# A change to a kernel

A Trainium2 kernel in Tile for eight cores. Each change is traced through the code before it is run; then its result is given, and at the end why.

## The inputs

From the reference program:

~~~python
D_MODEL = 1024
BATCH = 1
SEQ = 256
DEPTH = 2
DN_HEADS = 8
DN_DK = 128
DN_DV = 128
DN_CONV = 4
DN_CHUNK = 64
SB_HEADS = 8
SB_DH = 64
SB_BLOCK = 128
D_FF = 3584
N_EXPERTS = 8
TOP_K = 2
MOE_BLOCK = 128
EPS = 1e-6
N_DENSE = (DEPTH + 1) // 2
N_MOE = DEPTH // 2
N_BRANCH = 2
DN_QK = DN_HEADS * DN_DK
DN_V = DN_HEADS * DN_DV
SB_W = SB_HEADS * SB_DH
_WIDTHS = (2 * DN_QK + DN_V, DN_V, DN_HEADS, DN_HEADS, SB_W, SB_W, SB_W, N_BRANCH * D_MODEL)
IN_COLS = sum(_WIDTHS)
SPLIT_AT = tuple(int(s) for s in np.cumsum(_WIDTHS)[:-1])
kernel_name = "hybrid_deltanet_stickbreaking_moe_adaln"
_drawn_inputs = setup_float32
def setup_float32(seed: int = 0) -> dict:
    key = jax.random.key(0)
    ks = jax.random.split(key, 26)
    f32 = jnp.float32
    def nrm(k, shape, scale):
        return jax.random.normal(k, shape, f32) * scale
    L = DEPTH
    dt = jnp.exp(jax.random.uniform(ks[9], (L, DN_HEADS), f32, math.log(1e-3), math.log(1e-1)))
    return {
        "x": nrm(ks[0], (BATCH, SEQ, D_MODEL), 1.0),
        "c": nrm(ks[1], (BATCH, D_MODEL), 1.0),
        "ada_w": nrm(ks[2], (L, D_MODEL, 6 * D_MODEL), 0.5 * D_MODEL ** -0.5),
        "ada_b": nrm(ks[3], (L, 6 * D_MODEL), 0.02),
        "norm_mix": 1.0 + nrm(ks[4], (L, D_MODEL), 0.05),
        "norm_ffn": 1.0 + nrm(ks[5], (L, D_MODEL), 0.05),
        "w_in": nrm(ks[6], (L, D_MODEL, IN_COLS), D_MODEL ** -0.5),
        "conv_w": nrm(ks[7], (L, DN_CONV, 2 * DN_QK + DN_V), DN_CONV ** -0.5),
        "dn_a_log": jnp.log(jax.random.uniform(ks[8], (L, DN_HEADS), f32, 1.0, 16.0)),
        "dn_dt_bias": dt + jnp.log(-jnp.expm1(-dt)),
        "dn_out_norm": 1.0 + nrm(ks[10], (L, DN_DV), 0.05),
        "w_up_dn": nrm(ks[11], (L, DN_V, D_MODEL), DN_V ** -0.5),
        "w_up_sb": nrm(ks[12], (L, SB_W, D_MODEL), SB_W ** -0.5),
        "w_out": nrm(ks[13], (L, D_MODEL, D_MODEL), D_MODEL ** -0.5),
        "ffn_w1": nrm(ks[14], (N_DENSE, D_MODEL, D_FF), D_MODEL ** -0.5),
        "ffn_w3": nrm(ks[15], (N_DENSE, D_MODEL, D_FF), D_MODEL ** -0.5),
        "ffn_w2": nrm(ks[16], (N_DENSE, D_FF, D_MODEL), D_FF ** -0.5),
        "router_w": nrm(ks[17], (N_MOE, D_MODEL, N_EXPERTS), D_MODEL ** -0.5),
        "router_b": nrm(ks[18], (N_MOE, N_EXPERTS), 0.01),
        "moe_w1": nrm(ks[19], (N_MOE, N_EXPERTS, D_MODEL, D_FF), D_MODEL ** -0.5),
        "moe_w3": nrm(ks[20], (N_MOE, N_EXPERTS, D_MODEL, D_FF), D_MODEL ** -0.5),
        "moe_w2": nrm(ks[21], (N_MOE, N_EXPERTS, D_FF, D_MODEL), D_FF ** -0.5),
        "final_norm": 1.0 + nrm(ks[22], (D_MODEL,), 0.05),
    }
def setup_float32(seed=0):
    import zlib
    import numpy as np
    out = dict(_drawn_inputs(seed))
    spreads = {}
    factors = {'norm_mix': 2.989, 'dn_out_norm': 5.083, 'router_b': 32.734, 'norm_ffn': 4.529}
    for name, (base, spread) in spreads.items():
        noise = np.random.default_rng([zlib.crc32(name.encode()), seed]).standard_normal(out[name].shape)
        drawn = base * np.exp(spread * noise) if base else spread * noise
        out[name] = __import__('jax').numpy.asarray(drawn.astype(out[name].dtype))
    for name, factor in factors.items():
        out[name] = (out[name] * factor).astype(out[name].dtype)
    return out
def setup_inputs():
    return {k: jnp.asarray(v).astype(jnp.bfloat16) for k, v in setup_float32(0).items()}
~~~

## The kernel

This version passes the check below. Parts that the changes do not touch are left out, as marked.

~~~python
import numpy as np
import concourse.bass as bass
from concourse import mybir
ALL = ("core_a", "core_b", "hbm")
F32 = mybir.dt.float32
F16 = mybir.dt.float16
BF = mybir.dt.bfloat16
ALU = mybir.AluOpType
AF = mybir.ActivationFunctionType
AX = mybir.AxisListType
GROUPS = [list(range(8))]
EPS = 1e-6
LN_SET = "natural_log_exp_and_others"
SILU_SET = "silu_and_others"
NW = 962
C_K, C_Q, C_V, C_SV, C_BA, C_SQ, C_Z, C_GD, C_GS = 0, 128, 256, 384, 448, 450, 578, 706, 834
def input_shard_spec():
    return {
        "c": (None, ALL),
        "ada_w": (None, ALL, None),
        "norm_ffn": (None, ALL),
        "final_norm": (ALL,),
# ... lines 23 to 53 left out
N_TAB = 15
def kernel(tc, ins, outs):
    nc = tc.nc
    table = nc.inline_tensor(_tables())
    DEP = lambda cls: mybir.DependencyInfo(cls, mybir.DependencyReason.DATA)
    NOSYNC, SYNC = mybir.DependencyClass.NoSync, mybir.DependencyClass.Sync
    sb = tc.sbuf_pool(name="sb", bufs=1)
    sbw = tc.sbuf_pool(name="sbw", bufs=1)
    bigp = tc.sbuf_pool(name="big", bufs=1)
    psp = tc.psum_pool(name="psp", bufs=1)
    with sb as sb, sbw as sbw, bigp as big, psp as psp, tc.manual_schedule(engines={mybir.EngineType.SP}):
        rot = {"banks": list(range(8)), "i": 0}
        def bank(b, dt=F32):
            return psp.tile([128, 512 if dt == F32 else 1024], dt, name=f"ps{b}", tag=f"ps{b}")
        def ps(dt=F32):
            rot["i"] += 1
            return bank(rot["banks"][rot["i"] % len(rot["banks"])], dt)
        def S(shape, dt, name, tag=None):
            return sb.tile(shape, dt, name=name, tag=tag or name)
        CH = 8192
        A0, A1 = 14 * CH, 20 * CH
        reg = {"next": A0, "off": {}, "on": True}
        SZ = {F32: 4, F16: 2, BF: 2}
        def WO(shape, dt, name, tag=None, bufs=1):
            return sbw.tile(shape, dt, name=name, tag=tag or name, bufs=bufs)
        def RX(shape, name):
            t = sbw.tile([128, 8 * 258], F16, name=name, tag="rx", bufs=3)
            return t[0:shape[0], 0:8 * shape[2]].rearrange("p (r f) -> p r f", r=8)
        def W(shape, dt, name, bufs=1):
            if not reg["on"]:
                return WO(shape, dt, name)
            if name == "X" and name not in reg["off"]:
                reg["off"]["X"] = reg["next"]
                reg["next"] += 3072
            if name not in reg["off"]:
                size = (int(np.prod(shape[1:])) * SZ[dt] + 31) // 32 * 32
                reg["off"][name] = reg["next"]
                reg["next"] += size * bufs
                assert reg["next"] <= A1, (name, reg["next"] - A1)
            return big.tile(shape, dt, name=name, tag="A_" + name, offset=reg["off"][name], bufs=bufs)
        phase = {"pre": None, "insts": []}
        def act_phase(set_name):
            pre = nc.scalar.preload_act_table_set(set_name)
            for i in phase["insts"]:
                tc.add_manual_dep(pre.ins, i.ins.name, DEP(NOSYNC), reason="table order")
            phase["pre"], phase["insts"] = pre, []
        def act(out, in_, func, **kw):
            i = nc.scalar.activation(out, in_, func, **kw)
            if phase["pre"] is not None:
                tc.add_manual_dep(i.ins, phase["pre"].ins.name, DEP(NOSYNC), reason="table order")
            phase["insts"].append(i)
            return i
        act_phase(LN_SET)
        def bt(shape, dt, name, off):
            return big.tile(shape, dt, name=name, offset=off)
        w_in = [big.tile([128, 8, NW], BF, name=f"w_in{l}", tag="w_in", offset=12 * CH, bufs=1) for l in range(1)]
# ... lines 110 to 112 left out
        ada = [bt([128, 6144], BF, "ada0", 9 * CH), bt([128, 6144], BF, "ada1", 9 * CH + 12288)]
        def ld(out, in_, gate=None):
            i = nc.sync.dma_start(out=out, in_=in_)
            if gate is not None:
                tc.add_manual_dep(i.ins, gate.ins.name, DEP(SYNC), reason="paced load")
            return i
        tab = S([128, N_TAB, 128], F16, "tab")
        tsrc = table[:].rearrange("p (n f) -> p n f", f=128)
# ... lines 121 to 124 left out
        xf = big.tile([128, 2, 1024], BF, name="xf", offset=A0)
        reg["next"] += 4096
        ld(xf[:], ins["x"][0].rearrange("(t p) d -> p t d", p=128))
        pid = nc.partition_id()
        V_AB, V_CW, V_NM, V_NF, V_FN, V_ON = 0, 12, 36, 38, 40, 41
        NV = 43
# ... lines 131 to 144 left out
        def w_in_dmas(l, gate=None):
            src = ins["w_in"][l].rearrange("(k p) c -> p k c", p=128)
            if l:
                w_in.append(big.tile([128, 8, NW], BF, name=f"w_in{l}", tag="w_in", offset=12 * CH, bufs=1))
            t = w_in[l]
            wb = S([128, 8, 16], BF, f"wba{l}", "wba")
            o, h = pid * 128, pid * 64
            seq = [(C_K, 128, o + 1024), None, (C_SV, 64, h + 4112 + 1024), (C_Q, 128, o), (C_V, 128, o + 2048),
                   (C_SQ, 64, h + 4112), (C_SQ + 64, 64, h + 4112 + 512), (C_Z, 128, o + 3072),
                   (C_GD, 128, o + 5648), (C_GS, 128, o + 6672)]
            def one(e):
                def go(gate=None):
                    if e is None:
                        ld(wb[:], src[:, :, 4096:4112], gate)
                        nc.gpsimd.tensor_copy(t[:, :, C_BA:C_BA + 2], wb[:].rearrange("p k (a h) -> p k a h", a=2)[:, :, :, bass.ds(pid, 1)].rearrange("p k a h -> p k (a h)"))
                    else:
                        ld(t[:, :, e[0]:e[0] + e[1]], src[:, :, bass.ds(e[2], e[1])], gate)
                return go
            return [one(e) for e in seq]
        wud, wus, wo = [], [], []
        def up_dmas(l):
            def a(gate=None):
                t = S([128, 8, 128], BF, f"wud{l}", "wud")
                ld(t[:], ins["w_up_dn"][l].rearrange("(k p) c -> p k c", p=128), gate)
                wud.append(t)
            def b(gate=None):
                t = S([64, 8, 128], BF, f"wus{l}", "wus")
                ld(t[:], ins["w_up_sb"][l].rearrange("(k p) c -> p k c", p=64), gate)
                wus.append(t)
            def c(gate=None):
                t = S([128, 8, 128], BF, f"wo{l}", "wo")
                ld(t[:], ins["w_out"][l].rearrange("(k p) c -> p k c", p=128), gate)
                wo.append(t)
            return [b, a, c]
        m1, m3, m2 = [], [], []
        def moe_dmas():
            r = []
            for i in range(7):
                for j, (lst, nm) in enumerate(((m1, "moe_w1"), (m3, "moe_w3"))):
                    for h in range(2):
                        def go(gate=None, i=i, j=j, lst=lst, nm=nm, h=h):
                            if h == 0:
                                lst.append(bt([128, 8, 512], BF, f"{nm}_{i}", (2 * i + j) * CH))
                            ld(lst[i][:, 4 * h:4 * h + 4, :], ins[nm][0, 0].rearrange("(k p) c -> p k c", p=128)[:, 4 * h:4 * h + 4, i * 512:(i + 1) * 512], gate)
                        r.append(go)
            return r
        def w2_dmas():
            r = []
            for i in range(7):
                for h in range(2):
                    def go(gate=None, i=i, h=h):
                        if h == 0:
                            m2.append(bt([128, 4, 1024], BF, f"moe_w2_{i}", (14 + i if i < 6 else 0) * CH))
                        ld(m2[i][:, 2 * h:2 * h + 2, :], ins["moe_w2"][0, 0].rearrange("(k p) c -> p k c", p=128)[:, i * 4 + 2 * h:i * 4 + 2 * h + 2, :], gate)
                    r.append(go)
            return r
        bulk = []
        def pump(n, gate=None):
            for _ in range(min(n, len(bulk))):
                bulk.pop(0)(gate)
# ... lines 205 to 207 left out
        T = lambda n: tab[:, n, :]
        id16 = T(T_ID)
# ... lines 210 to 229 left out
        pv = ps(BF)
# ... lines 231 to 235 left out
        diag = []
# ... lines 237 to 239 left out
        def build_diag(l):
            for i in range(12):
                nc.vector.tensor_scalar(diag[l][:, i, :], idbf[:], vec[:, V_CW + 12 * l + i:V_CW + 12 * l + i + 1], None, op0=ALU.mult)
        xb = S([128, 2, 128], BF, "xb")
# ... lines 244 to 257 left out
        def bcast(out, in_, pattern, kind="repeat"):
            with tc.collective(replica_groups=GROUPS, shared_outs=[out], sems=1) as cc:
                inc = cc.remote_dma_broadcast_einops(out, in_, remote_sem=cc.sems[0], **{kind: pattern})
                cc.wait_inc(cc.sems[0], inc, acquire=[out])
        def ada_part(segs, tag, alloc):
            n = len(segs)
            p = alloc()
# ... lines 265 to 279 left out
        def make_wsc(l, which):
            nrm = V_NM + l if which == 0 else V_NF + l
            s = 1 if which == 0 else 4
            nc.vector.scalar_tensor_tensor(wsc[:, 2 * l + which:2 * l + which + 1], mods[l][:, s:s + 1], 1.0, vec[:, nrm:nrm + 1], op0=ALU.add, op1=ALU.mult)
        pxT = [ps(BF), ps(BF)]
        for k in range(8):
            for t in range(2):
                nc.tensor.transpose(pxT[k // 4][:, (k % 4) * 256 + 128 * t:(k % 4) * 256 + 128 * t + 128], xf[:, t, 128 * k:128 * k + 128], idbf[:])
        pad = ps()
        for j in range(2):
            for r in range(8):
                o = 2 * (8 * j + r)
                nc.tensor.matmul(pad[:, o:o + 2], ada[0][:, j * 1024 + r * 128:j * 1024 + r * 128 + 128], cact[:], start=True, stop=True)
        snda = S([128, 16], F32, "snda")
        g_snda = nc.vector.reduce_sum(snda[:], pad[:, 0:32].rearrange("p (n e) -> p n e", e=2), axis=AX.X)
        rcva = S([128, 8, 16], F32, "rcva")
        bcast(rcva[:], snda[:], "R p f -> S p R f")
        ld(tab[:, 2:N_TAB, :], tsrc[:, 2:N_TAB, :], g_snda)
        for g in w0[3:5]:
            g(g_snda)
        nc.gpsimd.tensor_copy(trils[:], T(T_TRILS))
        ld(xb[:], ins["x"][0].rearrange("(t p) d -> p t d", p=128)[:, :, bass.ds(pid * 128, 128)], g_snda)
        for g in w0[5:]:
            g(g_snda)
        ld(ada[0][:, 2048:6144], ins["ada_w"][0, :, 2048:6144], g_snda)
        ld(ada[1][:], ins["ada_w"][1], g_snda)
        ld(rbb[:], ins["router_b"][:, :].broadcast_to([128, 8]))
        ld(rw[:], ins["router_w"][0])
        for g in up_dmas(0):
            g()
        ld(f1[:], ins["ffn_w1"][0].rearrange("(k p) c -> p k c", p=128))
        ld(f3[:], ins["ffn_w3"][0].rearrange("(k p) c -> p k c", p=128))
        ld(f2[:], ins["ffn_w2"][0].rearrange("(k p) c -> p k c", p=112))
        bulk += moe_dmas()
        ssq = S([128, 2], F32, "ssq")
        for t in range(2):
            junk = W([128, 1024], BF, "X")
            act(junk[:], xf[:, t, :], AF.Square, accum_out=ssq[:, t:t + 1])
        reda = S([128, 16], F32, "reda")
        nc.vector.reduce_sum(reda[:], rcva[:].rearrange("p r n -> p n r"), axis=AX.X)
        nc.vector.tensor_tensor(reda[:], reda[:], veca[:, 0:16], ALU.add)
        wsa = S([128, 8], F32, "wsa")
        nc.vector.scalar_tensor_tensor(wsa[:], reda[:, 8:16], 1.0, veca[:, 16:24], op0=ALU.add, op1=ALU.mult)
        ha0 = sbw.tile([128, 8 * 258], F16, name="ha0", tag="rx", bufs=3)[:].rearrange("p (r f) -> p r f", r=8)
        hl0 = sbw.tile([128, 8 * 258], F16, name="hl0", tag="rx", bufs=3)[:].rearrange("p (r f) -> p r f", r=8)
        nc.vector.tensor_copy(ha0[:, :, 256:257].rearrange("p r o -> p (r o)"), reda[:, 0:8])
        for k in range(8):
            xk_ = pxT[k // 4][:, (k % 4) * 256:(k % 4) * 256 + 256]
            if k % 2:
                nc.vector.tensor_scalar(ha0[:, k, 0:256], xk_, wsa[:, k:k + 1], None, op0=ALU.mult)
            else:
                act(ha0[:, k, 0:256], xk_, AF.Copy, scale=wsa[:, k:k + 1])
            nc.vector.scalar_tensor_tensor(hl0[:, k, 0:256], xk_, wsa[:, k:k + 1], ha0[:, k, 0:256], op0=ALU.mult, op1=ALU.subtract)
        gates = {}
        def stats_part(n_extra=0, extra=None):
            sq = WO([128, 256], F32, "dg")
            act(sq[:], xs[:], AF.Square)
            p = ps()
            for t in range(2):
                nc.tensor.matmul(p[:, t:t + 1], sq[:, 128 * t:128 * t + 128], ones32[:, 0:1], start=True, stop=True)
            if extra:
                extra(p)
            st = WO([128, 2 + n_extra], F32, f"sts{n_extra}")
            gates["st"] = nc.vector.tensor_copy(st[:], p[:, 0:2 + n_extra])
            sa = WO([128, 8, 2 + n_extra], F32, f"sta{n_extra}")
            return st, sa
        def bcast2(out, in_, sa, st):
            with tc.collective(replica_groups=GROUPS, shared_outs=[out, sa], sems=2) as cc:
                i0 = cc.remote_dma_broadcast_einops(out, in_, remote_sem=cc.sems[0], repeat="R p f -> S p R f")
                i1 = cc.remote_dma_broadcast_einops(sa, st, remote_sem=cc.sems[1], repeat="R p f -> S p R f")
                cc.wait_inc(cc.sems[1], i1, acquire=[sa])
                cc.wait_inc(cc.sems[0], i0, acquire=[out])
        def stats_sum(sa, n):
            red = WO([128, n], F32, f"str{n}")
            nc.vector.reduce_sum(red[:], sa[:].rearrange("p r n -> p n r"), axis=AX.X)
            return red
        def send_h(l, which):
            pay = WO([128, 258], F16, "pay")
            i = 2 * l + which
            nc.vector.tensor_scalar(pay[:, 0:256], xs[:], wsc[:, i:i + 1], None, op0=ALU.mult)
            s = 0 if which == 0 else 3
            nc.vector.tensor_copy(pay[:, 256:258], mods[l][:, s:s + 1].to_broadcast([128, 2]))
            st, sa = stats_part()
            ha = RX([128, 8, 258], "ha")
            bcast2(ha[:], pay[:], sa[:], st[:])
            paced(l, which)
            return ha, stats_sum(sa, 2)
        def mk_rb(red):
            p = ps()
            for t in range(2):
                nc.tensor.matmul(p[:, 128 * t:128 * t + 128], red[:, t:t + 1].to_broadcast([128, 128]), id32[:], start=True, stop=True)
            rb = WO([128, 256], F32, "rb")
            act(rb[:], p[:, 0:256], AF.Ln, scale=1.0 / 1024, bias=epsc[:, 0:1])
            act(rb[:], rb[:], AF.Exp, scale=-0.5)
            return rb
        def paced(l, which):
            g = gates["st"]
            if (l, which) == (0, 1):
                bulk[0:0] = w_in_dmas(1)
                pump(10, g)
                pump(1, g)
            elif (l, which) == (1, 0):
                for f in up_dmas(1):
                    f(g)
                pump(12, g)
        def weave(main, fill, have):
            debt = 0.0
            while True:
                with tc.high_priority():
                    try:
                        gap = next(main)
                    except StopIteration:
                        break
                if isinstance(gap, str):
                    while gap not in have:
                        next(fill)
                    continue
                debt += gap or 0.0
                while debt > 0:
                    try:
                        debt -= next(fill) or 0.0
                    except StopIteration:
                        break
            for _ in fill:
                pass
        def rotator(banks):
            st = {"i": -1}
            def nxt(dt=F32):
                st["i"] += 1
                return bank(banks[st["i"] % len(banks)], dt)
            return nxt
        def mixer(l, hook=None):
            build_diag(l)
            if l == 0:
                ha, hl, red = ha0, hl0, ssq
            else:
                ha, red = send_h(l, 0)
                hl = None
            rb = mk_rb(red)
            if l == 0:
                px = ps(BF)
                for t in range(2):
                    nc.tensor.transpose(px[:, 128 * t:128 * t + 128], xb[:, t, :], idbf[:])
                nc.vector.tensor_copy(xs[:], px[:, 0:256])
            w = w_in[l]
            psm, psf = rotator(range(8)), rotator([4, 5, 6, 7])
            def proj(c0, n, alloc):
                p = alloc()
                for k in range(8):
                    nc.tensor.matmul(p[0:n, 0:257], w[:, k, c0:c0 + n], ha[:, k, 0:257], start=(k == 0), stop=(k == 7 and hl is None))
                    yield 0.14
                    if hl is not None:
                        nc.tensor.matmul(p[0:n, 0:256], w[:, k, c0:c0 + n], hl[:, k, 0:256], start=False, stop=(k == 7))
                        yield 0.14
                return p
            def run(g):
                try:
                    while True:
                        next(g)
                except StopIteration as e:
                    return e.value
            def conv_pre(p, s):
                P = W([128, 260], F16, f"P{s}")
                sh = W([128, 1], F32, f"shw{s}")
                nc.vector.tensor_tensor(P[:, 3:259], p[:, 0:256], rb[:], ALU.mult)
                nc.vector.tensor_scalar(P[:, 0:3], p[:, 256:257].to_broadcast([128, 3]), -1.0, None, op0=ALU.mult)
                nc.vector.tensor_tensor(sh[:], p[:, 256:257], sumw[:, l, s:s + 1], ALU.mult)
                return P, sh
            def conv_mm(P, s):
                p2 = psm()
                for i in range(4):
                    nc.tensor.matmul(p2[:, 0:256], diag[l][:, 3 * i + s, :], P[:, i:i + 256], start=(i == 0), stop=(i == 3))
                return p2
            def sig(dst, src):
                act(dst, src, AF.Exp, scale=-1.0)
                act(dst, dst, AF.Ln, bias=1.0)
                act(dst, dst, AF.Exp, scale=-1.0)
            def conv_post(p2, sh, nm, dt):
                xc = W([128, 256], F32, "xc" + nm)
                nc.vector.tensor_scalar(xc[:], p2[:, 0:256], sh[:, 0:1], -40.0, op0=ALU.add, op1=ALU.max)
                sg = W([128, 256], F32, "sg" + nm)
                sig(sg[:], xc[:])
                o = W([128, 256], dt, nm + "S")
                nc.vector.tensor_tensor(o[:], xc[:], sg[:], ALU.mult)
                return o
# ... lines 465 to 493 left out
            E = W([128, 8], F32, "E")
# ... lines 495 to 505 left out
            G = W([128, 2], F32, "G")
            nc.vector.tensor_copy(G[:], pGB[:, 256:258])
            X = W([128, 2, 128], F32, "X")
# ... lines 509 to 517 left out
            D = X
# ... lines 519 to 524 left out
            LT = W([128, 2, 128], F16, "LT")
            nc.vector.tensor_tensor(LT[:].rearrange("p t f -> p (t f)"), pkk[:, 0:256], D[:].rearrange("p t f -> p (t f)"), ALU.mult)
            LTm = W([128, 7, 2, 128], F16, "LTm")
            def mask(lv, eng):
                eng.tensor_tensor(LTm[:, lv], LT[:], T(T_LV0 + lv).unsqueeze(1).broadcast_to([128, 2, 128]), ALU.mult)
            mask(0, nc.vector)
            mask(1, nc.vector)
            for lv in range(2, 7):
                mask(lv, nc.gpsimd)
            vsb = W([128, 2, 64], F16, "vsb")
            nc.vector.tensor_copy(vsb[:], pt3[:, :, 0:64])
            psi = rotator([0, 1, 2, 3])
            out = {}
            Tt = [id16, id16]
            Ut = [id16, id16]
            def main():
                for lv in range(7):
# ... lines 542 to 544 left out
                    A = W([128, 2, 128], F16, "A")
                    nc.vector.tensor_scalar(A[:, 0, :], pa[:, 0:128], E[:, 0:1], None, op0=ALU.mult)
                    act(A[:, 1, :], pa[:, 128:256], AF.Copy, scale=E[:, 1:2])
                    last = lv == 6
                    pts = []
                    for t in range(2):
                        p = psi()
                        pts.append(p)
                        if not last:
                            nc.tensor.matmul(p[:, 0:128], id16, Tt[t], start=True, stop=False)
                        nc.tensor.matmul(p[:, 128:256], id16, Ut[t], start=last, stop=False)
                    yield 0.2
                    for t in range(2):
                        p = pts[t]
                        if not last:
                            nc.tensor.matmul(p[:, 0:128], Ut[t], A[:, t, :], start=False, stop=False)
                        nc.tensor.matmul(p[:, 128:256], A[:, t, :], Ut[t], start=False, stop=True)
                    Tn, Un = [], []
                    for t in range(2):
                        TU = W([128, 2, 128], F16, f"TU{t}", 2)
                        Tn.append(TU[:, 0, :])
                        Un.append(TU[:, 1, :])
                    if not last:
                        nc.vector.tensor_copy(Tn[0], pts[0][:, 0:128])
                        act(Tn[1], pts[1][:, 0:128], AF.Copy)
                    nc.vector.tensor_copy(Un[0], pts[0][:, 128:256])
                    act(Un[1], pts[1][:, 128:256], AF.Copy)
                    Tt[:], Ut[:] = Tn, Un
                    yield 0.35
                yield "bv"
                bv, kd, QK, qd = out["bv"], out["kd"], out["QK"], out["qd"]
                pu = psi()
                nc.tensor.matmul(pu[:, 0:128], Ut[0], bv[:, 0, :], start=True, stop=True)
                u0 = W([128, 128], F16, "u0")
                nc.vector.tensor_copy(u0[:], pu[:, 0:128])
                yield 0.3
                pS = psi()
                nc.tensor.matmul(pS[:, 0:128], kd[:], u0[:], start=True, stop=True)
                S1 = W([128, 128], F16, "S1")
                nc.vector.tensor_copy(S1[:], pS[:, 0:128])
                yield 0.3
                pK = psi()
                nc.tensor.matmul(pK[:, 0:128], kn[:, 128:256], S1[:], start=True, stop=True)
                r1 = W([128, 128], F16, "r1")
                nc.vector.scalar_tensor_tensor(r1[:], pK[:, 0:128], E[:, 4:5], bv[:, 1, :], op0=ALU.mult, op1=ALU.add)
                po = psi()
                nc.tensor.matmul(po[:, 0:128], u0[:], QK[:, 0, :], start=True, stop=True)
                nc.tensor.matmul(po[:, 128:256], S1[:], qd[:], start=True, stop=False)
                yield 0.3
                pn = psi()
                nc.tensor.matmul(pn[:, 0:128], Ut[1], r1[:], start=True, stop=True)
                vn = W([128, 128], F16, "vn")
                nc.vector.tensor_copy(vn[:], pn[:, 0:128])
                yield 0.3
                nc.tensor.matmul(po[:, 128:256], vn[:], QK[:, 1, :], start=False, stop=True)
                sqo = W([128, 256], BF, "sqk")
                act(sqo[:], po[:, 0:256], AF.Square)
                yield 0.3
                pr = psi()
                nc.tensor.matmul(pr[:, 0:256], onesbf[:], sqo[:], start=True, stop=True)
                ro = W([128, 256], F32, "rk")
                act(ro[:], pr[:, 0:256], AF.Ln, scale=1.0 / 128, bias=epsc[:, 1:2])
                act(ro[:], ro[:], AF.Exp, scale=-0.5)
                yield "zs"
                ot = W([128, 256], F32, "kS")
# ... lines 610 to 614 left out
                osa, osb = out["osa"], out["osb"]
                with tc.collective(replica_groups=GROUPS, shared_outs=[osa[:], oa[:]], sems=2) as cc:
                    i0 = cc.remote_dma_broadcast_einops(osa[:], osb[:], remote_sem=cc.sems[0], repeat="R p f -> S p R f")
                    i1 = cc.remote_dma_broadcast_einops(oa[:], oT[:], remote_sem=cc.sems[1], repeat="R p f -> S p R f")
                    cc.wait_inc(cc.sems[0], i0, acquire=[osa[:]])
                    cc.wait_inc(cc.sems[1], i1, acquire=[oa[:]])
                pump(1, g)
                out["oa"] = oa
            gz = W([128, 3, 256], F32, "gz")
            sgz = W([128, 3, 256], F32, "sgz")
            def gate_pre(j, p):
                shz = W([128, 1], F32, f"shz{j}")
                nc.vector.tensor_copy(shz[:], p[:, 256:257])
                nc.vector.tensor_tensor(gz[:, j, :], p[:, 0:256], rb[:], ALU.mult)
                nc.gpsimd.tensor_scalar(gz[:, j, :], gz[:, j, :], shz[:, 0:1], -40.0, op0=ALU.add, op1=ALU.max)
            def fill():
                p2v_P, shv = conv_pre(pv, 2)
                qS = conv_post(p2q, shq, "q", F32)
                yield 0.1
                p2v = conv_mm(p2v_P, 2)
                yield 0.5
                sqq = W([128, 256], BF, "sqq")
                act(sqq[:], qS[:], AF.Square)
                p = psf()
                nc.tensor.matmul(p[:, 0:256], onesbf[:], sqq[:], start=True, stop=True)
                yield 0.14
                vS = conv_post(p2v, shv, "v", F16)
                r = W([128, 256], F32, "rk")
                act(r[:], p[:, 0:256], AF.Ln, bias=epsc[:, 0:1])
                act(r[:], r[:], AF.Exp, scale=-0.5)
                qn = W([128, 256], F16, "nq")
                nc.vector.tensor_tensor(qn[:], qS[:], r[:], ALU.mult)
                yield 0.1
                p = yield from proj(C_SQ, 128, psf)
                shs_ = W([128, 1], F32, "shq")
                nc.vector.tensor_copy(shs_[:], p[:, 256:257])
                tq = W([128, 256], F32, "sgk")
                nc.vector.tensor_tensor(tq[:], p[:, 0:256], rb[:], ALU.mult)
                qk = W([128, 256], F16, "qk")
                act(qk[:], tq[:], AF.Identity, bias=shs_[:, 0:1])
                eG1 = W([128, 128], F32, "eG1")
                act(eG1[:], pGB[:, 128:256], AF.Exp)
                xk = W([128, 1], F32, "xk")
                nc.vector.tensor_tensor(xk[:], pGB[:, 127:128], G[:, 0:1], ALU.subtract)
                act(E[:, 2:3], xk[:], AF.Exp)
                act(E[:, 3:4], G[:, 1:2], AF.Exp)
                nc.vector.tensor_scalar(E[:, 4:5], E[:, 3:4], E[:, 1:2], -1.0, op0=ALU.mult, op1=ALU.mult)
                yield 0.1
                pkq = psf()
                for t in range(2):
                    s_ = slice(128 * t, 128 * t + 128)
                    nc.tensor.matmul(pkq[:, s_], kn[:, s_], qn[:, s_], start=True, stop=True)
                yield 0.14
                pvt = psf(F16)
                for t in range(2):
                    nc.tensor.transpose(pvt[:, 128 * t:128 * t + 128], vS[:, 128 * t:128 * t + 128], id16)
                nc.tensor.transpose(pvt[:, 256:384], kn[:, 0:128], id16)
                yield 0.2
                QK = W([128, 2, 128], F16, "QK")
# ... lines 674 to 691 left out
                yield 0.1
                pzz = psf()
                nc.tensor.matmul(pzz[:, 0:256], sk[:, 0:128], qk[0:64, 0:256], start=True, stop=True)
                nc.tensor.matmul(pzz[:, 256:384], sk[:, 128:256], qk[0:64, 128:256], start=True, stop=True)
                yield 0.2
                za = W([128, 384], F32, "za")
                act(za[:], pzz[:, 0:384], AF.Abs, scale=0.125)
                zc = W([128, 384], F32, "zc")
                nc.vector.tensor_scalar(zc[:], pzz[:, 0:384], 0.125, None, op0=ALU.mult)
                yield 0.1
                act(za[:], za[:], AF.Exp, scale=-1.0)
                yield 0.1
                act(za[:], za[:], AF.Ln, bias=1.0)
                yield 0.1
                pg = yield from proj(C_GD, 128, psf)
                spz = W([128, 384], F32, "spz")
                nc.vector.scalar_tensor_tensor(spz[:], zc[:], 0.0, za[:], op0=ALU.max, op1=ALU.add)
                gate_pre(1, pg)
                lz = W([128, 384], F32, "lz")
                yield 0.1
                nc.gpsimd.tensor_tensor(lz[:], zc[:], spz[:], ALU.subtract)
                for o in (0, 256):
                    nc.gpsimd.tensor_tensor(spz[:, o:o + 128], spz[:, o:o + 128], T(T_TRIUS), ALU.mult)
                yield 0.1
                pg = yield from proj(C_GS, 128, psf)
                gate_pre(2, pg)
                yield 0.1
                act(sgz[:], gz[:], AF.Exp, scale=-1.0)
                yield 0.1
                act(sgz[:], sgz[:], AF.Ln, bias=1.0)
                yield 0.1
                act(sgz[:], sgz[:], AF.Exp, scale=-1.0)
                zs = W([128, 256], F32, "zs")
                nc.vector.scalar_tensor_tensor(zs[:], sgz[:, 0, :], vec[:, V_ON + l:V_ON + l + 1], gz[:, 0, :], op0=ALU.mult, op1=ALU.mult)
                out["zs"] = zs
                pcum = psf()
                nc.tensor.matmul(pcum[:, 0:128], trils[:], spz[:, 0:128], start=True, stop=True)
                yield 0.3
                nc.tensor.matmul(pcum[:, 256:384], trils[:], spz[:, 256:384], start=True, stop=True)
                yield 0.3
                nc.tensor.matmul(pcum[:, 128:256], trils[:], spz[:, 128:256], start=True, stop=False)
                yield 0.3
                nc.tensor.matmul(pcum[:, 128:256], ones32[:], spz[:, 256:384], start=False, stop=True)
                yield 0.3
                nc.vector.tensor_tensor(lz[:], lz[:], pcum[:, 0:384], ALU.subtract)
                at = W([128, 384], F16, "at")
                act(at[:], lz[:], AF.Exp)
                for o in (0, 256):
                    nc.vector.tensor_tensor(at[:, o:o + 128], at[:, o:o + 128], T(T_TRIUS), ALU.mult)
                yield 0.1
                pos = psf()
                nc.tensor.matmul(pos[0:64, 0:128], vsb[:, 0, :], at[:, 0:128], start=True, stop=True)
                nc.tensor.matmul(pos[0:64, 128:256], vsb[:, 0, :], at[:, 128:256], start=True, stop=False)
                nc.tensor.matmul(pos[0:64, 128:256], vsb[:, 1, :], at[:, 256:384], start=False, stop=True)
                yield 0.2
                osb = W([64, 256], F16, "osb")
# ... lines 748 to 750 left out
                yield 0.1
                if hook:
                    yield from hook(psf)
            weave(main(), fill(), out)
            osa = out["osa"]
            pys = ps()
            for h in range(8):
                nc.tensor.matmul(pys[:, 0:256], wus[l][:, h, :], osa[:, h, :], start=(h == 0), stop=(h == 7))
            ms = W([128, 256], F32, "xcq")
            nc.vector.tensor_tensor(ms[:], sgz[:, 2, :], pys[:, 0:256], ALU.mult)
            pyd = ps()
            for h in range(8):
                nc.tensor.matmul(pyd[:, 0:256], wud[l][:, h, :], out["oa"][:, h, :], start=(h == 0), stop=(h == 7))
            md = W([128, 256], F32, "xck")
            nc.vector.tensor_tensor(md[:], sgz[:, 1, :], pyd[:, 0:256], ALU.mult)
            mm = W([128, 256], F16, "vS")
            g = nc.vector.tensor_tensor(mm[:], md[:], ms[:], ALU.add)
            ma = RX([128, 8, 256], "ma")
            bcast(ma[:], mm[:], "R p f -> S p R f")
            pump(1, g)
            pw = ps()
            for k in range(8):
                nc.tensor.matmul(pw[:, 0:256], wo[l][:, k, :], ma[:, k, :], start=(k == 0), stop=(k == 7))
            nc.vector.scalar_tensor_tensor(xs[:], pw[:, 0:256], mods[l][:, 2:3], xs[:], op0=ALU.mult, op1=ALU.add)
        def reduce_scatter(part, l):
            rcv = RX([128, 8, 256], "rcv")
            bcast(rcv[:], part[:], "R p S f -> S p R f", "rearrange")
            p = ps()
            for r in range(8):
                nc.tensor.matmul(p[:, 0:256], id16, rcv[:, r, :], start=(r == 0), stop=(r == 7))
            nc.vector.scalar_tensor_tensor(xs[:], p[:, 0:256], mods[l][:, 5:6], xs[:], op0=ALU.mult, op1=ALU.add)
        def ffn():
            ha, red = send_h(0, 1)
            rb = mk_rb(red)
            act_phase(SILU_SET)
            hid = W([112, 4, 256], F16, "X")
# ... lines 787 to 815 left out
        def moe(sh2_all):
# ... lines 817 to 828 left out
            def extra(p):
                for t in range(2):
                    nc.tensor.matmul(p[:, 2 + 8 * t:10 + 8 * t], hu[:, 128 * t:128 * t + 128], rw[:], start=True, stop=True)
                rws = WO([128, 8], F32, "rws")
                nc.vector.tensor_scalar(rws[:], rw32[:], mods[1][:, 3:4], None, op0=ALU.mult)
                nc.tensor.matmul(p[:, 18:26], ones32[:], rws[:], start=True, stop=True)
            st, sa = stats_part(24, extra)
            bcast2(hBx, hb[:], sa[:], st[:])
            rot["banks"] = [5, 6, 7]
            po = [bank(i) for i in range(4)]
# ... lines 839 to 841 left out
            w2b = w2_dmas()
            bulk[0:0] = w2b[0:4]
            bulk.extend(w2b[4:12])
            pump(len(bulk), g_hb)
            red = stats_sum(sa, 26)
            rinv = WO([128, 2], F32, "rinv")
            act(rinv[:], red[:, 0:2], AF.Ln, scale=1.0 / 1024, bias=epsc[:, 0:1])
            act(rinv[:], rinv[:], AF.Exp, scale=-0.5)
            act_phase(SILU_SET)
            lb = W([128, 8], F32, "lb")
            nc.vector.tensor_tensor(lb[:], red[:, 18:26], rbb[:], ALU.add)
            lg = W([128, 2, 8], F32, "lg")
            mx = W([128, 2, 8], F32, "mx")
            for t in range(2):
                nc.vector.scalar_tensor_tensor(lg[:, t, :], red[:, 2 + 8 * t:10 + 8 * t], rinv[:, t:t + 1], lb[:], op0=ALU.mult, op1=ALU.add)
                nc.vector.max(mx[:, t, :], lg[:, t, :])
            lr = W([128, 2], F32, "lr")
            nc.vector.tensor_copy(lr[:], lg[:, :, bass.ds(pid, 1)].rearrange("p t o -> p (t o)"))
            v1 = mx[:, :, 0:1].rearrange("p t o -> p (t o)")
            v2 = mx[:, :, 1:2].rearrange("p t o -> p (t o)")
# ... lines 862 to 898 left out
            hs = sbw.tile([128, 8 * 258], BF, name="hs", tag="rx", bufs=3)[:, 0:2048].rearrange("p (r f) -> p r f", r=8)
# ... lines 900 to 927 left out
            LAG = 12
            hq = [S([128, 4, 256], BF, f"hq{i}", t) for i, t in enumerate(("wud", "wus", "wo"))]
            def w2_mm(i):
                for d in range(8):
                    nc.tensor.matmul(po[d // 2][:, 256 * (d % 2):256 * (d % 2) + 256].shape_from_register(shp), m2[i // 4][:, i % 4, 128 * d:128 * d + 128], hids[i].shape_from_register(shp), start=(i == 0 and d % 2 == 0), stop=(i == 27 and d % 2 == 1))
            for i in range(28):
# ... lines 934 to 941 left out
                else:
                    hd = sb.tile([128, 256], BF, name=f"mhid{i % 4}", tag=f"mhid{i % 4}")[:]
# ... lines 944 to 1006 left out
        nc.vector.tensor_scalar(nA[:], nAe[:], -1.0, None, op0=ALU.mult)
        def hook0(alloc):
            yield from ada_part([(0, s) for s in range(2, 6)] + [(1, s) for s in range(6)], "b", alloc)
            make_wsc(0, 1)
            make_wsc(1, 0)
            make_wsc(1, 1)
# ... lines 1013 to 1023 left out
~~~

## The check

Each version is built for the chip and then run in the instruction-level simulator with its race detector on. The run must end, and the outputs must be finite and agree with the reference within bounds. A version can fail by a data race, a semaphore race, a deadlock, NaN or inf, wrong values, a read of memory that it has not written, or a refusal by the build. The simulator fills memory that was never written with NaN and refuses most reads of bytes that still belong to an earlier tile. Tile gives a tile its slot at its first write; tiles of one tag take their slots in the order in which the code first writes them, while other ready work may be reordered; a deadlock over slots is found when the kernel is built.

## Change 1, to the kernel above

~~~diff
--- before.py
+++ after.py
@@ -294,15 +294,19 @@
         g_snda = nc.vector.reduce_sum(snda[:], pad[:, 0:32].rearrange("p (n e) -> p n e", e=2), axis=AX.X)
         rcva = S([128, 8, 16], F32, "rcva")
         bcast(rcva[:], snda[:], "R p f -> S p R f")
-        ld(tab[:, 2:N_TAB, :], tsrc[:, 2:N_TAB, :], g_snda)
+        ssq = S([128, 2], F32, "ssq")
+        for t in range(2):
+            junk = W([128, 1024], BF, "X")
+            g_sq = act(junk[:], xf[:, t, :], AF.Square, accum_out=ssq[:, t:t + 1])
+        ld(tab[:, 2:N_TAB, :], tsrc[:, 2:N_TAB, :], g_sq)
         for g in w0[3:5]:
-            g(g_snda)
+            g(g_sq)
         nc.gpsimd.tensor_copy(trils[:], T(T_TRILS))
-        ld(xb[:], ins["x"][0].rearrange("(t p) d -> p t d", p=128)[:, :, bass.ds(pid * 128, 128)], g_snda)
+        ld(xb[:], ins["x"][0].rearrange("(t p) d -> p t d", p=128)[:, :, bass.ds(pid * 128, 128)], g_sq)
         for g in w0[5:]:
-            g(g_snda)
-        ld(ada[0][:, 2048:6144], ins["ada_w"][0, :, 2048:6144], g_snda)
-        ld(ada[1][:], ins["ada_w"][1], g_snda)
+            g(g_sq)
+        ld(ada[0][:, 2048:6144], ins["ada_w"][0, :, 2048:6144], g_sq)
+        ld(ada[1][:], ins["ada_w"][1], g_sq)
         ld(rbb[:], ins["router_b"][:, :].broadcast_to([128, 8]))
         ld(rw[:], ins["router_w"][0])
         for g in up_dmas(0):
@@ -311,10 +315,6 @@
         ld(f3[:], ins["ffn_w3"][0].rearrange("(k p) c -> p k c", p=128))
         ld(f2[:], ins["ffn_w2"][0].rearrange("(k p) c -> p k c", p=112))
         bulk += moe_dmas()
-        ssq = S([128, 2], F32, "ssq")
-        for t in range(2):
-            junk = W([128, 1024], BF, "X")
-            act(junk[:], xf[:, t, :], AF.Square, accum_out=ssq[:, t:t + 1])
         reda = S([128, 16], F32, "reda")
         nc.vector.reduce_sum(reda[:], rcva[:].rearrange("p r n -> p n r"), axis=AX.X)
         nc.vector.tensor_tensor(reda[:], reda[:], veca[:, 0:16], ALU.add)
@@ -330,7 +330,7 @@
             else:
                 act(ha0[:, k, 0:256], xk_, AF.Copy, scale=wsa[:, k:k + 1])
             nc.vector.scalar_tensor_tensor(hl0[:, k, 0:256], xk_, wsa[:, k:k + 1], ha0[:, k, 0:256], op0=ALU.mult, op1=ALU.subtract)
-        gates = {}
+        gates_ = {}
         def stats_part(n_extra=0, extra=None):
             sq = WO([128, 256], F32, "dg")
             act(sq[:], xs[:], AF.Square)
@@ -340,18 +340,18 @@
             if extra:
                 extra(p)
             st = WO([128, 2 + n_extra], F32, f"sts{n_extra}")
-            gates["st"] = nc.vector.tensor_copy(st[:], p[:, 0:2 + n_extra])
+            gates_["st"] = nc.vector.tensor_copy(st[:], p[:, 0:2 + n_extra])
             sa = WO([128, 8, 2 + n_extra], F32, f"sta{n_extra}")
             return st, sa
         def bcast2(out, in_, sa, st):
             with tc.collective(replica_groups=GROUPS, shared_outs=[out, sa], sems=2) as cc:
                 i0 = cc.remote_dma_broadcast_einops(out, in_, remote_sem=cc.sems[0], repeat="R p f -> S p R f")
                 i1 = cc.remote_dma_broadcast_einops(sa, st, remote_sem=cc.sems[1], repeat="R p f -> S p R f")
+                cc.wait_inc(cc.sems[0], i0, acquire=[out])
                 cc.wait_inc(cc.sems[1], i1, acquire=[sa])
-                cc.wait_inc(cc.sems[0], i0, acquire=[out])
         def stats_sum(sa, n):
             red = WO([128, n], F32, f"str{n}")
-            nc.vector.reduce_sum(red[:], sa[:].rearrange("p r n -> p n r"), axis=AX.X)
+            gates_["red"] = nc.vector.reduce_sum(red[:], sa[:].rearrange("p r n -> p n r"), axis=AX.X)
             return red
         def send_h(l, which):
             pay = WO([128, 258], F16, "pay")
@@ -361,6 +361,7 @@
             nc.vector.tensor_copy(pay[:, 256:258], mods[l][:, s:s + 1].to_broadcast([128, 2]))
             st, sa = stats_part()
             ha = RX([128, 8, 258], "ha")
+            warm(14, pay[:, 0:256])
             bcast2(ha[:], pay[:], sa[:], st[:])
             paced(l, which)
             return ha, stats_sum(sa, 2)
@@ -372,8 +373,12 @@
             act(rb[:], p[:, 0:256], AF.Ln, scale=1.0 / 1024, bias=epsc[:, 0:1])
             act(rb[:], rb[:], AF.Exp, scale=-0.5)
             return rb
+        def warm(n, src):
+            p = ps()
+            for _ in range(n):
+                nc.tensor.matmul(p[:, 0:256], id16, src, start=True, stop=True)
         def paced(l, which):
-            g = gates["st"]
+            g = gates_["st"]
             if (l, which) == (0, 1):
                 bulk[0:0] = w_in_dmas(1)
                 pump(10, g)
@@ -423,12 +428,13 @@
                 nc.vector.tensor_copy(xs[:], px[:, 0:256])
             w = w_in[l]
             psm, psf = rotator(range(8)), rotator([4, 5, 6, 7])
-            def proj(c0, n, alloc):
+            def proj(c0, n, alloc, fine=True):
+                hl_ = hl if fine else None
                 p = alloc()
                 for k in range(8):
-                    nc.tensor.matmul(p[0:n, 0:257], w[:, k, c0:c0 + n], ha[:, k, 0:257], start=(k == 0), stop=(k == 7 and hl is None))
+                    nc.tensor.matmul(p[0:n, 0:257], w[:, k, c0:c0 + n], ha[:, k, 0:257], start=(k == 0), stop=(k == 7 and hl_ is None))
                     yield 0.14
-                    if hl is not None:
+                    if hl_ is not None:
                         nc.tensor.matmul(p[0:n, 0:256], w[:, k, c0:c0 + n], hl[:, k, 0:256], start=False, stop=(k == 7))
                         yield 0.14
                 return p
@@ -445,8 +451,8 @@
                 nc.vector.tensor_scalar(P[:, 0:3], p[:, 256:257].to_broadcast([128, 3]), -1.0, None, op0=ALU.mult)
                 nc.vector.tensor_tensor(sh[:], p[:, 256:257], sumw[:, l, s:s + 1], ALU.mult)
                 return P, sh
-            def conv_mm(P, s):
-                p2 = psm()
+            def conv_mm(P, s, alloc=None):
+                p2 = (alloc or psm)()
                 for i in range(4):
                     nc.tensor.matmul(p2[:, 0:256], diag[l][:, 3 * i + s, :], P[:, i:i + 256], start=(i == 0), stop=(i == 3))
                 return p2
@@ -533,6 +539,14 @@
                 mask(lv, nc.gpsimd)
             vsb = W([128, 2, 64], F16, "vsb")
             nc.vector.tensor_copy(vsb[:], pt3[:, :, 0:64])
+            p2v_P, shv = conv_pre(pv, 2)
+            eG1 = W([128, 128], F32, "eG1")
+            act(eG1[:], pGB[:, 128:256], AF.Exp)
+            xk = W([128, 1], F32, "xk")
+            nc.vector.tensor_tensor(xk[:], pGB[:, 127:128], G[:, 0:1], ALU.subtract)
+            act(E[:, 2:3], xk[:], AF.Exp)
+            act(E[:, 3:4], G[:, 1:2], AF.Exp)
+            nc.vector.tensor_scalar(E[:, 4:5], E[:, 3:4], E[:, 1:2], -1.0, op0=ALU.mult, op1=ALU.mult)
             psi = rotator([0, 1, 2, 3])
             out = {}
             Tt = [id16, id16]
@@ -553,7 +567,7 @@
                         if not last:
                             nc.tensor.matmul(p[:, 0:128], id16, Tt[t], start=True, stop=False)
                         nc.tensor.matmul(p[:, 128:256], id16, Ut[t], start=last, stop=False)
-                    yield 0.2
+                    yield 0.5
                     for t in range(2):
                         p = pts[t]
                         if not last:
@@ -570,19 +584,19 @@
                     nc.vector.tensor_copy(Un[0], pts[0][:, 128:256])
                     act(Un[1], pts[1][:, 128:256], AF.Copy)
                     Tt[:], Ut[:] = Tn, Un
-                    yield 0.35
+                    yield 0.5
                 yield "bv"
                 bv, kd, QK, qd = out["bv"], out["kd"], out["QK"], out["qd"]
                 pu = psi()
                 nc.tensor.matmul(pu[:, 0:128], Ut[0], bv[:, 0, :], start=True, stop=True)
                 u0 = W([128, 128], F16, "u0")
                 nc.vector.tensor_copy(u0[:], pu[:, 0:128])
-                yield 0.3
+                yield 0.5
                 pS = psi()
                 nc.tensor.matmul(pS[:, 0:128], kd[:], u0[:], start=True, stop=True)
                 S1 = W([128, 128], F16, "S1")
                 nc.vector.tensor_copy(S1[:], pS[:, 0:128])
-                yield 0.3
+                yield 0.5
                 pK = psi()
                 nc.tensor.matmul(pK[:, 0:128], kn[:, 128:256], S1[:], start=True, stop=True)
                 r1 = W([128, 128], F16, "r1")
@@ -590,16 +604,16 @@
                 po = psi()
                 nc.tensor.matmul(po[:, 0:128], u0[:], QK[:, 0, :], start=True, stop=True)
                 nc.tensor.matmul(po[:, 128:256], S1[:], qd[:], start=True, stop=False)
-                yield 0.3
+                yield 0.5
                 pn = psi()
                 nc.tensor.matmul(pn[:, 0:128], Ut[1], r1[:], start=True, stop=True)
                 vn = W([128, 128], F16, "vn")
                 nc.vector.tensor_copy(vn[:], pn[:, 0:128])
-                yield 0.3
+                yield 0.5
                 nc.tensor.matmul(po[:, 128:256], vn[:], QK[:, 1, :], start=False, stop=True)
                 sqo = W([128, 256], BF, "sqk")
                 act(sqo[:], po[:, 0:256], AF.Square)
-                yield 0.3
+                yield 0.5
                 pr = psi()
                 nc.tensor.matmul(pr[:, 0:256], onesbf[:], sqo[:], start=True, stop=True)
                 ro = W([128, 256], F32, "rk")
@@ -622,16 +636,19 @@
                 out["oa"] = oa
             gz = W([128, 3, 256], F32, "gz")
             sgz = W([128, 3, 256], F32, "sgz")
+            def gates():
+                for j, c0 in ((1, C_GD), (2, C_GS)):
+                    gate_pre(j, run(proj(c0, 128, psf, False)))
+                sig(sgz[:, 1:3, :], gz[:, 1:3, :])
             def gate_pre(j, p):
                 shz = W([128, 1], F32, f"shz{j}")
                 nc.vector.tensor_copy(shz[:], p[:, 256:257])
                 nc.vector.tensor_tensor(gz[:, j, :], p[:, 0:256], rb[:], ALU.mult)
-                nc.gpsimd.tensor_scalar(gz[:, j, :], gz[:, j, :], shz[:, 0:1], -40.0, op0=ALU.add, op1=ALU.max)
+                nc.vector.tensor_scalar(gz[:, j, :], gz[:, j, :], shz[:, 0:1], -40.0, op0=ALU.add, op1=ALU.max)
             def fill():
-                p2v_P, shv = conv_pre(pv, 2)
                 qS = conv_post(p2q, shq, "q", F32)
                 yield 0.1
-                p2v = conv_mm(p2v_P, 2)
+                p2v = conv_mm(p2v_P, 2, psf)
                 yield 0.5
                 sqq = W([128, 256], BF, "sqq")
                 act(sqq[:], qS[:], AF.Square)
@@ -652,13 +669,6 @@
                 nc.vector.tensor_tensor(tq[:], p[:, 0:256], rb[:], ALU.mult)
                 qk = W([128, 256], F16, "qk")
                 act(qk[:], tq[:], AF.Identity, bias=shs_[:, 0:1])
-                eG1 = W([128, 128], F32, "eG1")
-                act(eG1[:], pGB[:, 128:256], AF.Exp)
-                xk = W([128, 1], F32, "xk")
-                nc.vector.tensor_tensor(xk[:], pGB[:, 127:128], G[:, 0:1], ALU.subtract)
-                act(E[:, 2:3], xk[:], AF.Exp)
-                act(E[:, 3:4], G[:, 1:2], AF.Exp)
-                nc.vector.tensor_scalar(E[:, 4:5], E[:, 3:4], E[:, 1:2], -1.0, op0=ALU.mult, op1=ALU.mult)
                 yield 0.1
                 pkq = psf()
                 for t in range(2):
@@ -703,24 +713,15 @@
                 yield 0.1
                 act(za[:], za[:], AF.Ln, bias=1.0)
                 yield 0.1
-                pg = yield from proj(C_GD, 128, psf)
                 spz = W([128, 384], F32, "spz")
                 nc.vector.scalar_tensor_tensor(spz[:], zc[:], 0.0, za[:], op0=ALU.max, op1=ALU.add)
-                gate_pre(1, pg)
                 lz = W([128, 384], F32, "lz")
                 yield 0.1
                 nc.gpsimd.tensor_tensor(lz[:], zc[:], spz[:], ALU.subtract)
                 for o in (0, 256):
                     nc.gpsimd.tensor_tensor(spz[:, o:o + 128], spz[:, o:o + 128], T(T_TRIUS), ALU.mult)
                 yield 0.1
-                pg = yield from proj(C_GS, 128, psf)
-                gate_pre(2, pg)
-                yield 0.1
-                act(sgz[:], gz[:], AF.Exp, scale=-1.0)
-                yield 0.1
-                act(sgz[:], sgz[:], AF.Ln, bias=1.0)
-                yield 0.1
-                act(sgz[:], sgz[:], AF.Exp, scale=-1.0)
+                sig(sgz[:, 0, :], gz[:, 0, :])
                 zs = W([128, 256], F32, "zs")
                 nc.vector.scalar_tensor_tensor(zs[:], sgz[:, 0, :], vec[:, V_ON + l:V_ON + l + 1], gz[:, 0, :], op0=ALU.mult, op1=ALU.mult)
                 out["zs"] = zs
@@ -751,7 +752,9 @@
                 yield 0.1
                 if hook:
                     yield from hook(psf)
-            weave(main(), fill(), out)
+            with tc.manual_schedule(engines={mybir.EngineType.PE, mybir.EngineType.SP}):
+                weave(main(), fill(), out)
+            gates()
             osa = out["osa"]
             pys = ps()
             for h in range(8):
@@ -767,6 +770,7 @@
             g = nc.vector.tensor_tensor(mm[:], md[:], ms[:], ALU.add)
             ma = RX([128, 8, 256], "ma")
             bcast(ma[:], mm[:], "R p f -> S p R f")
+            warm(16, mm[:])
             pump(1, g)
             pw = ps()
             for k in range(8):
@@ -774,6 +778,7 @@
             nc.vector.scalar_tensor_tensor(xs[:], pw[:, 0:256], mods[l][:, 2:3], xs[:], op0=ALU.mult, op1=ALU.add)
         def reduce_scatter(part, l):
             rcv = RX([128, 8, 256], "rcv")
+            warm(16, part[:, 7, :])
             bcast(rcv[:], part[:], "R p S f -> S p R f", "rearrange")
             p = ps()
             for r in range(8):
@@ -842,8 +847,9 @@
             w2b = w2_dmas()
             bulk[0:0] = w2b[0:4]
             bulk.extend(w2b[4:12])
-            pump(len(bulk), g_hb)
+            pump(1, g_hb)
             red = stats_sum(sa, 26)
+            pump(len(bulk), gates_["red"])
             rinv = WO([128, 2], F32, "rinv")
             act(rinv[:], red[:, 0:2], AF.Ln, scale=1.0 / 1024, bias=epsc[:, 0:1])
             act(rinv[:], rinv[:], AF.Exp, scale=-0.5)
~~~

### Trace

1. Hunks in order.
- The `ssq` Square loop moves up. Its last instruction is kept as `g_sq`, which now gates the loads of `tab`, `w0[3:]`, `xb` and both `ada` tiles.
- `gates` becomes `gates_`; `stats_sum` stores `gates_["red"]`.
- `bcast2` waits on `sems[0]` first, then `sems[1]`.
- `warm(n, src)` is new: one `ps()` tile and n matmuls. It is called with `pay`, `mm` and `part[:, 7, :]`.
- `proj` gains `fine`; `conv_mm` gains `alloc`.
- `conv_pre(pv, 2)`, `eG1`, `xk` and the writes of `E[:, 2:5]` move ahead of `main`/`fill`.
- The yields of `main` grow.
- A new function `gates()` takes the C_GD and C_GS projections out of `fill` and runs them after `weave`. Its clamp moves to Vector, and `sig` is split into columns 0 and 1:3.
- `weave` runs under manual order for PE and SP.
- In `moe`, pump 1 is gated on `g_hb` and the rest on `gates_["red"]`.

2. Can gating on `g_sq` tie a knot on the manually ordered SP? The Squares read `xf`, whose load `ld(xf[:], ...)` is earlier and ungated, and they write `junk` and `ssq`. The table preload comes from `act_phase(LN_SET)`. None of the gated loads feeds them. The second `junk` waits only for the release of the first. No cycle.

3. Does the move shift the "X" region? No printed `W` call lies between the new and the old place, so "X" gets the same `reg["next"]`. It reserves 3072 bytes plus 2048 for the [128,1024] BF tile. Later users need 1024 (`X`, F32 2x128) and 2048 (`hid`, F16 4x256). The other moved tiles (`P2`, `shw2`, `eG1`, `xk`, `shz1`, `shz2`) only change the order of the same 32-byte-rounded sizes, so the total against A1 is unchanged.

4. Names: `paced` and `stats_part` use `gates_`. Inside `mixer`, `gates` is a function that refers to `run`, `proj`, `gate_pre` and `sig`, all bound before it is called. `warm` is defined after `send_h` but before any call. Whether a left-out line still reads `gates["st"]` cannot be seen.

5. `bcast2`: both broadcasts are issued before either wait, each on its own semaphore with its own count (`i0`, `i1`). Swapping the waits only delays `sa` until `out` has come. Each acquire still names the buffer of its own semaphore, so no wait loses its increment.

6. `warm` operands: `id16` is F16 [128,128]; `pay[:, 0:256]` and `mm` are F16 [128,256]. `part` is sent into `rcv`, an F16 [128,8,256] tile, under "R p S f", so `part[:, 7, :]` is [128,256]; its declaration is left out. The output is 256 fp32 columns, 1 KiB, within a bank. Each matmul has `start=True`, so repeats overwrite finitely; the Trainium skill's PSUM page says `first_mm` clears the bits of the whole bank. Could that harm a live group? The tile owns its entire bank, as `bank` makes [128,512] F32, so no other group shares it.

7. Can the extra `ps()` be stuck behind a live tile? In `mixer` it follows `mm`, hence the reads of `pyd` and `pys`. In `reduce_scatter` it depends on the finished `part`. In `send_h` it follows the `stats_part` tile, whose reader is the `st` copy. PE is not manually ordered at those places. It shifts later rotor positions, but banks are still tags handed over by release.

8. Now PE order inside `weave`. A deadlock over banks needs a PE instruction waiting for a bank whose release runs through a later PE instruction.
- `main` uses banks 0 to 3. If `pa` is also a `psi()` tile (its line is left out), each level takes three: level 0 takes 0,1,2; level 1 takes 3,0,1; level 6 takes 2,3,0. Then `pu`=1, `pS`=2, `pK`=3, `po`=0, `pn`=1, `pr`=2. `po` is not overtaken: only two tiles follow it.
- `fill` uses 4 to 7: `p2v`=4, `p`=5, SQ=6, `pkq`=7, `pvt`=4. By then `p2v` has its only reader, `conv_post` on Vector, written before. The old `psm()` call there could have landed in `main`'s banks; `alloc=psf` removes that.
- `pv` and `pGB` are now read before the section. `p2q` is still read at the start of `fill`, but by Vector, which is not held to code order, so a `psf` tile over its bank waits for no later PE work.
Lines 542–544 and 674–691 are left out.

9. Moved scalars: `xk` reads `G[:, 0:1]`, written from `pGB[:, 256:258]` just above. `E[:, 4:5]` reads `E[:, 1:2]`, which level 0 of `main` also needs, so its writer stands in the earlier left-out setup. `E[:, 2:5]` is then complete before its first reader. This closes as a dependency Tile tracks.

10. The "rx" tag has three slots. Layer 0 holds `ha0` and `hl0`; if `osa` and `oa` are `RX` tiles as their shapes suggest, four want slots before `gates()` reads `ha` in the code. Is that a deadlock? `hl0` is not read by `gates()`, because of `fine=False`: its last readers lie within `fill`, before `main` gets "zs". So its slot can free for the fourth tile. `ma` is next and is first written after `gates()`, when `ha0` is done. Even if the fourth tile needed `ha0`'s slot, the `gates()` matmuls need only `ha`, `w` and banks 4 to 7, and no PE instruction printed inside `weave` reads `oa` or `osa`. Layer 1 has no `hl`, so `ha`, `osa`, `oa` fit.

11. `proj` with `fine=False`: `hl_` is None, so k=7 carries `stop=True` and the group closes. Layer-0 gates lose the fp16 residual, a relative change near 2^-11 per element of `ha0`; layer 1 already runs without it. That is rounding size, feeding only sigmoids of the two gates.

12. `gz`/`sgz`: `sig(sgz[:, 0, :], gz[:, 0, :])` needs `gz[:, 0]`. The old full-width Exp at that point read it too, so its writer is earlier, in lines left out. Columns 1:3 are written by both `gate_pre` calls, then read by `sig`, then by `ms` (column 2) and `md` (column 1). Nobody reads them sooner: `zs` takes column 0 only. The Vector clamp is F32 in SBUF with a [128,1] scalar, and the -40 floor still bounds Exp at e^40, finite.

13. `moe` pumps: `pump(1, g_hb)` runs `w2b[0]`, which has h=0 and allocates `moe_w2_0`. `stats_sum` sets `gates_["red"]` before the second pump, which drains the rest. `red` needs `sa`, whose send depends on none of those loads, so SP cannot block its own gate. `w2b[1]` finds `m2[0]` already appended.

14. Weighing: no printed line gives a certain fault. The riskiest new access is the late read of `ha` in `gates()` against the three "rx" slots under in-order PE; `hl_ = hl if fine else None` closes it by freeing `hl0`, with no PE reader of `oa` in `weave`. Left-out bank uses remain as doubt. The forecast is a pass.

Verdict before the run: it passes the check (chance of passing: 77 in 100).

### Result

The version passed the check.

## Why change 1 passed

A near version deadlocked:

~~~text
concourse.bass_interp.DeadlockException: Deadlock detected!
Tile diag1_176 (needed by I-1254, InstTensorScalarPtr from kernel.py::242) is waiting for a slot of tag 'diag' of pool 'sb' (bufs=1); all of that tag's slots are held by diag0_175.
Tile oa_811 (needed by I-812, InstRemoteDMABroadcastHostgenTriggerAnt from kernel.py::621) is waiting for a slot of tag 'rx' of pool 'sbw' (bufs=3); all of that tag's slots are held by ha0_270, hl0_271, osa_777.
Tile ps2_497 (needed by I-498, InstMatmult from kernel.py::456) is waiting for a slot of tag 'ps2' (without tag= or offset=, a tile's tag is its name) of pool 'psp' (bufs=1); all of that tag's slots are held by ps2_481.
[cut]
~~~

From that version to this one (the hunks that bear on the fault; 4 others are left out):

~~~diff
--- before.py
+++ after.py
@@ -451,6 +452,6 @@
                 nc.vector.tensor_tensor(sh[:], p[:, 256:257], sumw[:, l, s:s + 1], ALU.mult)
                 return P, sh
-            def conv_mm(P, s):
-                p2 = psm()
+            def conv_mm(P, s, alloc=None):
+                p2 = (alloc or psm)()
                 for i in range(4):
                     nc.tensor.matmul(p2[:, 0:256], diag[l][:, 3 * i + s, :], P[:, i:i + 256], start=(i == 0), stop=(i == 3))
@@ -638,8 +647,7 @@
                 nc.vector.tensor_scalar(gz[:, j, :], gz[:, j, :], shz[:, 0:1], -40.0, op0=ALU.add, op1=ALU.max)
             def fill():
-                p2v_P, shv = conv_pre(pv, 2)
                 qS = conv_post(p2q, shq, "q", F32)
                 yield 0.1
-                p2v = conv_mm(p2v_P, 2)
+                p2v = conv_mm(p2v_P, 2, psf)
                 yield 0.5
                 sqq = W([128, 256], BF, "sqq")
~~~

With PE held to code order inside `weave`, a tile may not wait for a bank whose release needs a later PE instruction. The weak place is `fill` cutting into a level of `main` between its two groups of matmuls. The line that keeps it right is `p2v = conv_mm(p2v_P, 2, psf)` with `p2 = (alloc or psm)()`: `psf` has banks 4 to 7, `psi` 0 to 3.

The near version called `psm()`, over all eight banks, and drew `ps2`. I-498 is the matmul of `conv_mm`. Counting ids back from `ps2_497`: `conv_post` takes 489 to 496, `conv_pre` 484 to 488, two `id16` matmuls 482 and 483, so `ps2_481` is the second `pts` tile of level 0. Its matmuls with `A` and its readers follow the `yield 0.5`, behind I-498 on PE: a cycle. `diag1_176` waits because I-498 still has to read `diag0`; the `oa_811` line likely follows from the stopped PE too.

In the kernel before the change `conv_mm` also used `psm()`, but only SP was manual, so PE work could be reordered. The rule comes from the code's manual order and the message. The build finds the cycle, so nothing reaches a chip.

The trace in hindsight. Step 8 decided it: "The old `psm()` call there could have landed in `main`'s banks" is exactly the near version's fault.

Step 5 is false in "only delays `sa` until `out` has come": here `cc.wait_inc` executes nothing, and readers of `sa` wait on `sems[1]`, not on `sems[0]`, whichever is declared first.

Step 3 is false in "plus 2048": once `reg["off"]["X"]` is set, `if name not in reg["off"]` skips the second reservation, so "X" holds 3072 bytes in all, and the 2048-byte tile lies within them.

Step 14 ranked the three "rx" slots above the banks; the cycle the ids pin is over `ps2`. Step 10's guess that `osa` and `oa` use "rx" is confirmed by the message. Step 8's guess that `pa` is a `psi()` tile fits the id count. Steps 9 and 12 rested on left-out writers. The pass settles these doubts for the simulator.

To carry over. When a change puts PE under manual order around interleaved generators, check that every PSUM tile one side takes comes from banks the other side cannot hold open across a yield.
